# A change to a kernel

A Trainium2 kernel in Tile. Each change is traced through the code before it is run; then its result is given, and at the end why.

## The inputs

From the reference program:

~~~python
D_MODEL = 2048
BATCH = 1
SEQ = 256
DEPTH = 1
CHUNK = 64
PLE_DIM = 256
EPS = 1e-6
ATT_HEAD_DIM = 64
ATT_WIDTH = D_MODEL // 2
ATT_HEADS = ATT_WIDTH // ATT_HEAD_DIM
BAND_CHUNKS = 9
MAX_REL_DIST = 256
GLA_HEADS = 4
GLA_WIDTH = D_MODEL // 2
GLA_DV = GLA_WIDTH // GLA_HEADS
GLA_KEY_WIDTH = GLA_WIDTH // 2
GLA_DK = GLA_KEY_WIDTH // GLA_HEADS
GLA_GATE_RANK = 16
GLA_GATE_TAU = 16.0
MIX_WIDTH = ATT_WIDTH + GLA_WIDTH
IN_SPLITS = (ATT_WIDTH, ATT_WIDTH, ATT_WIDTH,
             GLA_KEY_WIDTH, GLA_KEY_WIDTH,
             GLA_WIDTH, GLA_WIDTH,
             GLA_GATE_RANK)
IN_PROJ_WIDTH = sum(IN_SPLITS)
D_FF = 5632
CONV_WIDTH = 3
HEAD_DIM = 128
ATTN_HEADS = 8
RET_HEADS = 8
ATTN_WIDTH = ATTN_HEADS * HEAD_DIM
RET_WIDTH = RET_HEADS * HEAD_DIM
MIX_WIDTH_2 = ATTN_WIDTH + RET_WIDTH
IN_COLS = 3 * ATTN_WIDTH + 4 * RET_WIDTH
D_FF_2 = -(-(8 * D_MODEL) // (3 * 256)) * 256
MOBA_BLOCK = 256
MOBA_TOPK = 3
MOBA_Q_CHUNK = 32
RET_CHUNK = 128
RMS_EPS = 1e-6
def setup_inputs(seed=0):
    out = dict(first_inputs(seed))
    for name, value in second_inputs(seed + 1).items():
        if name != "x":
            out[name + "_2"] = value
    return out
def setup_inputs(seed=0):
    import zlib
    import numpy as np
    out = dict(_drawn_inputs(seed))
    spreads = {}
    factors = {'b_ffn_conv': 3.295,
     'norm_ple_w': 5.771,
     'q_norm_2': 8.0,
     'k_norm_2': 8.0,
     'g_ret_2': 2.937,
     'g_ple_2': 22.1,
     'b_ple_gate_2': 200.0}
    for name, (base, spread) in spreads.items():
        noise = np.random.default_rng([zlib.crc32(name.encode()), seed]).standard_normal(out[name].shape)
        drawn = base * np.exp(spread * noise) if base else spread * noise
        out[name] = __import__('jax').numpy.asarray(drawn.astype(out[name].dtype))
    for name, factor in factors.items():
        out[name] = (out[name] * factor).astype(out[name].dtype)
    return out
~~~

## The kernel

This version passes the check below. Parts that the changes do not touch are left out, as marked.

~~~python
import numpy as np
import concourse.bass as bass
from concourse import mybir
F32 = mybir.dt.float32
F32R = mybir.dt.float32r
I32 = mybir.dt.int32
AF = mybir.ActivationFunctionType
ALU = mybir.AluOpType
PSUM = bass.MemoryType.PSUM
P = 128
T = 256
D = 2048
KT = D // P
FF = 5632
EPS = 1e-6
FMIN = float(np.finfo(np.float32).min)
NEG = -1e30
HALVES = ((0, 24), (24, 44))
def weight_plan():
    tiles = []
    def gemm(kts, chunks):
        for ch in chunks:
            for k in range(kts[0], kts[1], 2):
                tiles.append((k, ch))
    def cols(name, bounds):
        return [[(name, a, b)] for a, b in bounds]
    def even(name, lo, hi, step=512):
        return cols(name, [(c, c + step) for c in range(lo, hi, step)])
# ... lines 29 to 51 left out
def plan_offsets(tiles):
    out, off = [], 0
    for k, ch in tiles:
        w = sum(b - a for _, a, b in ch)
        out.append((off, w))
        off += P * 2 * w
    return out, off
VEC = [
# ... lines 60 to 64 left out
VOFF = {}
_o = 0
for _n, _w in VEC:
    VOFF[_n] = _o
    _o += _w
NV = _o
class Net:
    LOADS = 5
    AHEAD = 2
    def __init__(self, nc, tc, pools, ins, out):
        self.nc, self.tc = nc, tc
        self.sp, self.wp, self.ps = pools
        self.ins, self.out = ins, out
        self.plan = weight_plan()
        self.offs, _ = plan_offsets(self.plan)
        self.i = 0
        self.raw, self.H, self.L = {}, {}, {}
        self.ev, self.side = [], []
        self.done = set()
        self.nacc = 0
        self.forced = []
    def t(self, tag, shape, dt=F32, bufs=1, name=None):
        return self.sp.tile(shape, dt, tag=tag, name=name or tag, bufs=bufs)
    def psum(self, tag, bufs):
        return self.ps.tile([P, 512], F32, tag=tag, name=tag, bufs=bufs)
    def acc(self):
        return self.psum("acc", 4)
    def sc(self):
        return self.psum("sc", 2)
    def tr(self):
        return self.psum("tr", 1)
    def pv(self):
        return self.psum("pv", 1)
    def load(self, i):
        if i >= len(self.plan):
            return
        off, w = self.offs[i]
        r = self.wp.tile([P, 1024], F32, tag="raw", name="raw", bufs=5)
        self.nc.sync.dma_start(
            r[:, : 2 * w], self.ins["weights"][off : off + P * 2 * w].rearrange("(p f) -> p f", p=P))
        self.raw[i] = r
    def split(self, i):
        if i >= len(self.plan):
            return
        w2 = 2 * self.offs[i][1]
        r = self.raw.pop(i)
        h = self.wp.tile([P, 1024], F32R, tag="wh", name="wh", bufs=3)
        l = self.wp.tile([P, 1024], F32R, tag="wl", name="wl", bufs=3)
        self.nc.scalar.activation(h[:, :w2], r[:, :w2], AF.Copy)
        self.nc.vector.tensor_sub(l[:, :w2], r[:, :w2], h[:, :w2].bitcast(F32))
        self.H[i], self.L[i] = h, l
    def prime(self, n0, n1):
        for i in range(n0, n1):
            self.load(i)
    def slot(self):
        i = self.i
        self.i += 1
        self.load(i + self.LOADS)
        self.split(i + self.AHEAD)
        self.tick()
        return self.H.pop(i), self.L.pop(i), self.offs[i][1]
    def step(self, q, j=0):
        g = q[j]
        try:
            next(g)
        except StopIteration:
            q.remove(g)
    def tick(self):
        if self.ev:
            self.step(self.ev)
        if self.side:
            self.step(self.side)
    def need(self, key):
        n = 0
        while key not in self.done:
            n += 1
            assert n < 10000 and (self.ev or self.side), key
            self.tick()
        if n:
            self.forced.append((self.i, key, n))
    def wait(self, key):
        while key not in self.done:
            yield
    def begin_chunk(self):
        c = self.nacc
        self.nacc += 1
        if c >= 2:
            self.need(("acc", c - 2))
        return c, [self.acc(), self.acc()]
    def mm(self, out, lhsT, rhs, start, stop, **kw):
        self.nc.tensor.matmul(out, lhsT, rhs, start=start, stop=stop, skip_group_check=True, **kw)
    def prod_b(self, acts, acc, width=512):
# ... lines 157 to 172 left out
    def prod_a(self, acts, acc, width=512):
# ... lines 174 to 190 left out
    def chunk(self, kind, acts, evict, width=512):
        c, acc = self.begin_chunk()
        (self.prod_a if kind == "A" else self.prod_b)(acts, acc, width)
        def run():
            yield from evict(acc)
            self.done.add(("acc", c))
        self.ev.append(run())
    def v2(self, ap):
        return ap.rearrange("p (b t) -> p b t", b=2)
    def bc2(self, ap):
        return ap.unsqueeze(1).broadcast_to([P, 2, ap.shape[-1]])
    def col(self, name, j):
        o = VOFF[name] + j
        return self.vec[:, o : o + 1]
    def rsqrt(self, y, m, n):
        nc = self.nc
        sh = self.t("nsh", [P, 16], I32, bufs=2)[:, :n]
        tt = self.t("nt", [P, 16], F32, bufs=2)[:, :n]
        nc.vector.tensor_single_scalar(sh, m.bitcast(I32), 1, ALU.logical_shift_right)
        nc.vector.tensor_scalar(y.bitcast(I32), sh, -1.0, float(0x5F3759DF), ALU.mult, ALU.add)
        nc.vector.tensor_scalar(m, m, -0.5, None, ALU.mult)
        for _ in range(3):
            nc.vector.tensor_mul(tt, y, y)
            nc.vector.tensor_mul(tt, tt, m)
            nc.vector.scalar_tensor_tensor(y, tt, 1.5, y, ALU.add, ALU.mult)
    def hilo(self, R, j, src, scale):
        nc = self.nc
        hi, lo = R[:, j, 0, :], R[:, j, 1, :]
        nc.scalar.activation(hi, src, AF.Copy, scale=scale)
        nc.vector.scalar_tensor_tensor(lo, src, scale, hi.bitcast(F32), ALU.mult, ALU.subtract)
    def square_sum(self, src, sq, first):
        nc = self.nc
        if first:
            nc.scalar.activation(sq, src, AF.Square)
        else:
            s = self.t("tq", [P, 512], bufs=2)
            s = self.v2(s)
            nc.scalar.activation(s, src, AF.Square)
            nc.vector.tensor_add(sq, sq, s)
    def new_sq(self, tag="sq"):
        return self.v2(self.t(tag, [P, 512], bufs=1))
    def region(self, n, name):
        return self.t(f"R{n}", [P, 8, 2, T], F32R, name=name)
    def acts_of(self, regions, n, key):
        return [(regions[k // 8][:, k % 8, 0, :], regions[k // 8][:, k % 8, 1, :], (key, k)) for k in range(n)]
    def col_sums(self, sq):
        nc = self.nc
        s = self.t("ty", [P, 512], bufs=3)[:, :T]
        nc.vector.tensor_add(s, sq[:, 0, :], sq[:, 1, :])
        ss = self.pv()
        for t in range(2):
            self.mm(ss[:, t * P : t * P + P], s[:, t * P : t * P + P], self.ones, True, True)
        return ss[:, 0 : 2 * P : P]
    def spread(self, colv, dst):
        b = self.pv()
        for t in range(2):
            self.mm(b[:, t * P : t * P + P], colv[:, t : t + 1].broadcast_to([P, P]), self.ident, True, True)
        self.nc.scalar.activation(dst, b[:, :T], AF.Copy)
    def row_scale(self, sq, key):
        nc = self.nc
        rc = self.t("rc", [P, 2], bufs=3)
        rb = self.t("rb", [P, T], bufs=3)
        def run():
            ss = self.col_sums(sq)
            m = self.t("nm", [P, 16], bufs=2)[:, :2]
            nc.vector.tensor_scalar(m, ss, 1.0 / D, EPS, ALU.mult, ALU.add)
            self.rsqrt(rc, m, 2)
            yield
            self.spread(rc, rb)
            self.done.add(key)
            yield
        return rc, rb, run()
    def consts(self):
        nc, ins = self.nc, self.ins
        self.vec = self.t("vec", [P, NV])
        nc.scalar.dma_start(self.vec, ins["vec"])
        self.X = self.t("X", [P, KT, T])
        self.ident = self.t("ident", [P, P])
        self.ones = self.t("ones", [P, P])
        nc.gpsimd.memset(self.ones, 1.0)
    def late_consts(self):
        nc, ins = self.nc, self.ins
        nc.scalar.dma_start(self.ident, ins["ident"])
        self.gmask = self.t("gmask", [P, P], I32)
        nc.scalar.dma_start(self.gmask, ins["gmask"])
        self.up16 = self.t("up16", [16, 512])
        nc.scalar.dma_start(self.up16, ins["up16"])
    def build(self):
        nc = self.nc
        self.consts()
        R = [self.region(0, "h0a"), self.region(1, "h0b")]
        sq = self.new_sq()
        for q in range(8):
            nc.sync.dma_start(self.X[:, 2 * q : 2 * q + 2, :], self.ins["xT"][:, 2 * q : 2 * q + 2, :])
            if q < self.LOADS:
                self.load(q)
            if q == 1:
                self.late_consts()
        def first(q):
            for k in (2 * q, 2 * q + 1):
                self.hilo(R[k // 8], k % 8, self.X[:, k, :], self.col("norm_mix_w", k))
                self.done.add(("h", k))
        first(0)
        self.split(0)
        first(1)
        self.split(1)
        def rest():
            for q in range(2, 8):
                first(q)
                if q % 2:
                    yield
            for q in range(8):
                self.square_sum(self.X[:, 2 * q : 2 * q + 2, :], sq, q == 0)
                if q % 4 == 3:
                    yield
            yield from rs
            self.done.add("h_end")
        self.rc, self.rb, rs = self.row_scale(sq, "rs1")
        self.ev.append(rest())
        self.mix1(self.acts_of(R, KT, "h"))
        self.ffn(1)
        self.ple(1)
        self.mix2()
        self.ffn(2)
        self.ple(2)
        assert self.i == len(self.plan)
        while self.ev or self.side:
            self.tick()
    def mix1(self, acts):
        nc = self.nc
        rc, rb = self.rc, self.rb
# ... lines 322 to 324 left out
        vg = self.t("S8b", [P, 2, 1024], name="vg")
        R4 = self.t("R4", [P, 4, 4, T], name="gla")
        gq, gk, ga, gz = (R4[:, i] for i in range(4))
        glr = self.t("glr", [P, 2, 16])
        def scaled_b(dst, scale):
            def ev(acc):
                yield from self.wait("rs1")
                for b in range(2):
                    nc.vector.scalar_tensor_tensor(
                        dst[:, 2 * b : 2 * b + 2, :], self.v2(acc[b]), scale, self.bc2(rb), ALU.mult, ALU.mult)
                    yield
            return ev
        def scaled_a(dst, c0, w, key=None, extra=None):
            def ev(acc):
                yield from self.wait("rs1")
                for t in range(2):
                    nc.scalar.activation(dst[:, t, c0 : c0 + w], acc[t][:, :w], AF.Copy, scale=rc[:, t : t + 1])
                    if extra is not None:
                        nc.vector.tensor_scalar(extra[:, t, :], acc[t][:, w : w + 16], rc[:, t : t + 1], None, ALU.mult)
                    yield
                if key:
                    self.done.add(key)
            return ev
# ... lines 348 to 356 left out
        def start():
            yield from self.wait("va")
            yield from side
            self.done.add("att1")
        self.side.append(start())
        self.chunk("B", acts, scaled_b(gq, 128 ** -0.5))
        def evk(acc):
            yield from scaled_b(gk, 1.0)(acc)
            self.done.add("gk")
        self.chunk("B", acts, evk)
        self.chunk("A", acts, scaled_a(vg, 0, 512))
        self.chunk("A", acts, scaled_a(vg, 512, 512, "vg"))
        st = {}
        self.side.append(self.gla(gq, gk, ga, gz, glr, vg, st))
        def evr(c):
            def ev(acc):
                yield from self.wait(("go", 3))
                rg = ga.rearrange("p a t -> p (a t)").rearrange("p (a t) -> p a t", a=2)
                for t in range(2):
                    nc.scalar.activation(rg[:, t, :], acc[t], AF.Silu, scale=rc[:, t : t + 1])
                yield
                o, rs = st["o"], st["rs"]
                for h in range(2):
                    for t in range(2):
                        hh = 2 * c + h
                        seg = o[:, t, hh * 256 : hh * 256 + 256]
                        nc.vector.scalar_tensor_tensor(
                            seg, seg, rs[:, hh * 2 + t : hh * 2 + t + 1], rg[:, t, h * 256 : h * 256 + 256], ALU.mult, ALU.mult)
                yield
                if c == 0:
                    yield from self.wait("att1")
                    st["Y1"] = self.region(3, "y1b")
                for h in range(2):
                    hh = 2 * c + h
                    pt = self.sc()
                    for b in range(2):
                        for t in range(2):
                            nc.tensor.transpose(pt[:, b * T + t * P : b * T + t * P + P],
                                                o[:, t, hh * 256 + b * P : hh * 256 + b * P + P], self.ident)
                    for b in range(2):
                        self.hilo(st["Y1"], 2 * hh + b, pt[:, b * T : b * T + T], self.col("gla_norm_w", b))
                        self.done.add(("y", 8 + 2 * hh + b))
                    yield
# ... lines 400 to 403 left out
        c, acc = self.begin_chunk()
# ... lines 405 to 407 left out
    def out_proj(self, acts, c0, acc0, r0, regs, wname, key):
        R = [self.region(r, f"{key}{r}") for r in regs]
        sq = self.new_sq()
        self.hR, self.hkey = R, key
        self.rc, self.rb, rs = self.row_scale(sq, (key, "rs"))
        for c in range(4):
            if c == 0:
                n, acc = c0, acc0
            else:
                n, acc = self.begin_chunk()
            self.prod_b(acts, acc)
            self.ev.append(self.ev_resid(n, acc, c, R, sq, wname, key, rs))
    def ev_resid(self, n, acc, c, R, sq, wname, key, rs):
        nc = self.nc
        for q in range(2):
            k0 = 4 * c + 2 * q
            x = self.X[:, k0 : k0 + 2, :]
            nc.vector.tensor_add(x, x, self.v2(acc[q]))
            if q == 1:
                self.done.add(("acc", n))
            for k in (k0, k0 + 1):
                self.hilo(R[k // 8], k % 8, self.X[:, k, :], self.col(wname, k))
                self.done.add((key, k))
            self.square_sum(x, sq, k0 == 0)
            yield
        if c == 3:
            yield from rs
    def att1(self, qT, kT, va, Y0):
        nc = self.nc
        bias, Pm, PT, st = {}, {}, {}, {}
        def fetch(g):
            if g < 8:
                b = self.t("aB", [P, 2, T], bufs=2)
                nc.sync.dma_start(b, self.ins["bias"][:, 2 * g : 2 * g + 2, :])
                nc.gpsimd.memset(b[0:64, :, 192:256], FMIN)
                bias[g] = b
        def scores(h):
            if h % 2 == 0:
                fetch(h // 2 + 1)
            b = bias[h // 2][:, h % 2, :]
            hp, blk = slice((h % 2) * 64, (h % 2) * 64 + 64), h // 2
            s = self.sc()
            self.mm(s[:, 0:128], qT[hp, blk, 0:128], kT[hp, blk, 0:128], True, True)
            self.mm(s[:, 128:384], qT[hp, blk, 128:256], kT[hp, blk, :], True, True)
            self.softmax(h, s, [b[:, 128:256], b], FMIN, Pm)
        for g in range(1):
            fetch(g)
        for s in range(18):
# ... lines 456 to 467 left out
            yield
    def softmax(self, h, s, masks, floor, Pm, scale=(None, None)):
        nc = self.nc
        p = self.t("aP", [P, 384], bufs=2)
# ... lines 472 to 487 left out
    def turn(self, h, Pm, PT):
        nc = self.nc
        p = Pm.pop(h)
        t = self.tr()
        for i in range(3):
            nc.tensor.transpose(t[:, i * P : i * P + P], p[:, i * P : i * P + P], self.ident)
        o = self.t("aT", [P, 384], bufs=2)
        nc.scalar.activation(o, t[:, :384], AF.Copy)
        PT[h] = o
    def values(self, h, PT, v, out, cols):
        p = PT.pop(h)
        self.mm(out[:, 0:T], v[:, 0, cols], p[:, 0:256], True, False)
        self.mm(out[:, P:T], v[:, 1, cols], p[:, 256:384], False, True)
    def hilo_plain(self, R, j, src):
        nc = self.nc
        nc.scalar.activation(R[:, j, 0, :], src, AF.Copy)
        nc.vector.tensor_sub(R[:, j, 1, :], src, R[:, j, 0, :].bitcast(F32))
    def gla(self, gq, gk, ga, gz, glr, vg, st):
        nc = self.nc
        flat = lambda a: a.rearrange("p a t -> p (a t)")
        zf, af, qf, kf = flat(gz), flat(ga), flat(gq), flat(gk)
        reset = self.t("g4", [P, 1024], name="greset")
        nc.gpsimd.memset(reset, 1.0)
        nc.gpsimd.memset(reset.rearrange("p (c t) -> p c t", t=64)[:, :, 0:1], 0.0)
        pt = self.tr()
        for t in range(2):
            nc.tensor.transpose(pt[0:16, t * P : t * P + P], glr[:, t, :], self.ident)
        glT = self.t("glT", [16, T])
        nc.scalar.activation(glT, pt[0:16, :T], AF.Copy)
        yield
        for g in range(2):
            z = self.sc()
            for b in range(2):
                j = 2 * g + b
                self.mm(z[:, b * T : b * T + T], self.up16[:, j * P : j * P + P], glT, True, True)
                nc.vector.tensor_scalar(gz[:, j, :], z[:, b * T : b * T + T], self.col("b_gla_gate", j), None, ALU.add)
        yield
        nc.scalar.activation(af, zf, AF.Abs)
        nc.scalar.activation(af, af, AF.Exp, scale=-1.0)
        yield
        nc.scalar.activation(af, af, AF.Ln, bias=1.0)
        nc.vector.scalar_tensor_tensor(zf, zf, 0.0, af, ALU.min, ALU.subtract)
        yield
        nc.vector.tensor_tensor_scan(af, reset, zf, 0.0, ALU.mult, ALU.add)
        yield
        ge = self.t("g4", [P, 1024], name="ge")
        dec = self.t("gdec", [P, 16])
        ch = lambda a: a.rearrange("p (c t) -> p c t", t=64)
        nc.scalar.activation(ge, af, AF.Exp, scale=1.0 / 16)
        yield from self.wait("gk")
        nc.vector.tensor_mul(qf, qf, ge)
        nc.vector.tensor_copy(dec.unsqueeze(2), ch(ge)[:, :, 63:64])
        yield
        nc.vector.tensor_sub(ch(zf), ch(af)[:, :, 63:64].broadcast_to([P, 16, 64]), ch(af))
        nc.scalar.activation(ge, af, AF.Exp, scale=-1.0 / 16)
        nc.scalar.activation(zf, zf, AF.Exp, scale=1.0 / 16)
        yield
        nc.vector.tensor_mul(ge, ge, kf)
# ... lines 546 to 548 left out
        kinv = ge.rearrange("p (a t) -> p a t", a=4)
        yield from self.wait("vg")
        o = self.t("S8a", [P, 2, 1024], name="go")
        ss = self.t("gss", [P, 8])
        rs = self.t("grs", [P, 8])
        st["o"], st["rs"] = o, rs
        for h in range(4):
            hs = slice(h * 256, h * 256 + 256)
            am = self.t("gAm", [P, 2, P], bufs=2)
            nc.gpsimd.memset(am, 0.0)
            kt = self.tr()
            at = self.sc()
            for t in range(2):
                ts = slice(t * P, t * P + P)
                nc.tensor.transpose(kt[:, ts], gz[:, h, ts], self.ident)
                self.mm(at[:, ts], kinv[:, h, ts], gq[:, h, ts], True, True)
            ke = self.t("gke", [P, T], bufs=1)
            nc.scalar.activation(ke, kt[:, :T], AF.Copy)
            nc.vector.copy_predicated(am, self.bc2(self.gmask), self.v2(at[:, :T]))
            yield
            u0, u1 = self.sc(), self.tr()
            S = self.t("gS", [P, 3, T])
            for c in range(3):
                r = slice((c % 2) * 64, (c % 2) * 64 + 64)
                u = u1[:, :T] if c == 2 else u0[:, c * T : c * T + T]
                self.mm(u, ke[r, (c // 2) * P : (c // 2) * P + P], vg[r, c // 2, hs], True, True)
                if c == 0:
                    nc.vector.tensor_copy(S[:, 0, :], u)
                else:
                    nc.vector.scalar_tensor_tensor(S[:, c, :], S[:, c - 1, :], dec[:, 4 * h + c : 4 * h + c + 1], u, ALU.mult, ALU.add)
            yield
            po = self.sc()
            for t in range(2):
                ot = po[:, t * T : t * T + T]
                self.mm(ot, am[:, t, :], vg[:, t, hs], t == 0, False)
                for c in (2 * t, 2 * t + 1):
                    if c == 0:
                        continue
                    r = slice((c % 2) * 64, (c % 2) * 64 + 64)
                    self.mm(ot[r], gq[:, h, c * 64 : c * 64 + 64], S[:, c - 1, :], False, True)
                sq = self.t("tq", [P, 512], bufs=2)
                nc.scalar.activation(sq[:, :T], ot, AF.Square, accum_out=ss[:, 2 * h + t : 2 * h + t + 1])
                nc.vector.tensor_copy(o[:, t, hs], ot)
            yield
        m = self.t("nm", [P, 16], bufs=2)[:, :8]
        nc.vector.tensor_scalar(m, ss, 1.0 / 256, EPS, ALU.mult, ALU.add)
        self.rsqrt(rs, m, 8)
        self.done.add(("go", 3))
        yield
    def ffn(self, blk):
        nc = self.nc
        hk = self.hkey
        acts = self.acts_of(self.hR, KT, hk)
        regs = (2, 3, 4) if blk == 1 else (0, 1, 4)
        hn = (0, 1) if blk == 1 else (2, 3)
        rb, rskey = self.rb, (hk, "rs")
        key = f"p{blk}"
        for half, (a, b) in enumerate(HALVES):
            G = [self.region(r, f"g{blk}{half}{r}") for r in regs]
            gk = f"g{blk}{half}"
            for c in range(a // 2, b // 2):
                ev = self.ev_glu1 if blk == 1 else self.ev_glu2
                self.chunk("B", acts, ev(c, c - a // 2, G, gk, rb, rskey))
            gacts = self.acts_of(G, b - a, gk)
            if half:
                R = [self.region(r, f"hp{r}") for r in hn]
# ... lines 615 to 624 left out
    def ev_add(self, n, acc, c):
        for q in range(2):
            x = self.X[:, 4 * c + 2 * q : 4 * c + 2 * q + 2, :]
            self.nc.vector.tensor_add(x, x, self.v2(acc[q]))
            yield
        self.done.add(("acc", n))
    def put_g(self, G, gk, j, src):
        nc = self.nc
        R = G[j // 8]
        hi, lo = R[:, j % 8 : j % 8 + 2, 0, :], R[:, j % 8 : j % 8 + 2, 1, :]
        nc.scalar.activation(hi, src, AF.Copy)
        nc.vector.tensor_sub(lo, src, hi.bitcast(F32))
        self.done.add((gk, j))
        self.done.add((gk, j + 1))
    def ev_glu1(self, c, cl, G, gk, rb, rskey):
        nc = self.nc
        def ev(acc):
            yield from self.wait(rskey)
            ys = []
            for q in range(2):
                u = self.t("tU", [P, 2, T + 2], bufs=2)
                nc.gpsimd.memset(u[:, :, 0:2], 0.0)
                nc.vector.tensor_mul(u[:, :, 2 : T + 2], self.v2(acc[q]), self.bc2(rb))
                yield
                y = self.v2(self.t("ty", [P, 512], bufs=3))
                for b in range(2):
                    j = q * 44 + 2 * c + b
                    nc.scalar.activation(y[:, b, :], u[:, b, 0:T], AF.Identity, scale=self.col("cw0", j), bias=self.col("b_ffn_conv", j))
                    nc.vector.scalar_tensor_tensor(y[:, b, :], u[:, b, 1 : T + 1], self.col("cw1", j), y[:, b, :], ALU.mult, ALU.add)
                    nc.vector.scalar_tensor_tensor(y[:, b, :], u[:, b, 2 : T + 2], self.col("cw2", j), y[:, b, :], ALU.mult, ALU.add)
                ys.append(y)
                yield
            nc.scalar.activation(ys[0], ys[0], AF.Gelu_apprx_tanh)
            nc.vector.tensor_mul(ys[1], ys[0], ys[1])
            self.put_g(G, gk, 2 * cl, ys[1])
            yield
        return ev
    def ev_glu2(self, c, cl, G, gk, rb, rskey):
        nc = self.nc
        def ev(acc):
            yield from self.wait(rskey)
            g = self.v2(self.t("ty", [P, 512], bufs=3))
            nc.vector.tensor_mul(g, self.v2(acc[0]), self.bc2(rb))
            s = self.v2(self.t("ty", [P, 512], bufs=3))
            nc.vector.tensor_mul(s, self.v2(acc[1]), self.bc2(rb))
            yield
            nc.scalar.activation(g, g, AF.Silu)
            nc.vector.tensor_mul(s, s, g)
            yield
            self.put_g(G, gk, 2 * cl, s)
            yield
        return ev
    def ple(self, blk):
# ... lines 678 to 680 left out
        rb, rskey = self.rb, (hk, "rs")
# ... lines 682 to 692 left out
        for c in range(4):
# ... lines 694 to 696 left out
            def gate(acc=acc, sig=sig, c=c):
                yield from self.wait(rskey)
                for q in range(2):
                    s = self.v2(self.t("ty", [P, 512], bufs=3))
                    nc.vector.tensor_mul(s, self.v2(acc[q]), self.bc2(rb))
                    if blk == 1:
                        nc.scalar.activation(s, s, AF.Sigmoid)
                    else:
                        for b in range(2):
                            nc.scalar.activation(s[:, b, :], s[:, b, :], AF.Sigmoid, bias=self.col("b_ple_gate_2", 4 * c + 2 * q + b))
                    sig.append(s)
# ... lines 708 to 710 left out
            def both(acc=acc, sig=sig, c=c, pj=pj, n=n, gate=gate):
                yield from gate()
                self.done.add(("acc", n))
                yield
                yield from self.wait(("pj", blk, c))
                yield from self.ev_ple(blk, c, pj, sig, ex)
                self.done.add(("ple", blk, c))
            g = both()
            self.ev.append(g)
            self.prod_b(pacts, pj)
            self.done.add(("pj", blk, c))
        if blk == 1:
            self.ex = ex
    def ev_ple(self, blk, c, pj, sig, ex):
        nc = self.nc
        for q in range(2):
            k0 = 4 * c + 2 * q
            x = self.X[:, k0 : k0 + 2, :]
            s = sig[q]
            nc.vector.tensor_mul(s, s, self.v2(pj[q]))
            nc.vector.tensor_add(x, x, s)
            if blk == 2:
                nc.sync.dma_start(self.out[:, k0 : k0 + 2, :], x)
                continue
            self.square_sum(x, ex["sq"], k0 == 0)
            for k in (k0, k0 + 1):
                nc.vector.tensor_scalar(self.X[:, k, :], self.X[:, k, :], self.col("final_norm_w", k), None, ALU.mult)
                self.hilo(ex["R"][k // 8], k % 8, self.X[:, k, :], self.col("g_mix_2", k))
                self.done.add(("m2", k))
            yield
            self.square_sum(x, ex["sqw"], k0 == 0)
            yield
    def mix2(self):
        nc, ins = self.nc, self.ins
        ex = self.ex
        acts = self.acts_of(ex["R"], KT, "m2")
        rf = self.t("rc", [P, 2], bufs=3, name="rf")
        rfb = self.t("rb", [P, T], bufs=3, name="rfb")
        rc = self.t("rc", [P, 2], bufs=3, name="rc2")
        rb = self.t("rb", [P, T], bufs=3, name="rb2")
        r2 = self.t("r2", [P, 2])
        tabs = self.t("g4", [P, 4, 2, P], name="tabs")
        ropeA = self.t("tU", [P, 2, T + 2], bufs=2, name="ropeA").rearrange("p a t -> p (a t)")[:, :512].rearrange("p (s t d) -> p s t d", s=2, t=2)
        nc.scalar.dma_start(ropeA, ins["ropeA"])
        qk = self.t("aP", [P, 384], bufs=2, name="qkn")[:, :T].rearrange("p (a d) -> p a d", a=2)
        nc.scalar.dma_start(qk, ins["qkn"])
        tr_ = self.t("tabR", [P, 2, T])
        nc.scalar.dma_start(tr_, ins["ropeR"])
        mask = self.t("aB", [P, 2, T], bufs=2, name="cmask").rearrange("p a t -> p (a t)")[:, :T]
        nc.scalar.dma_start(mask, ins["cmask"])
        def prep():
            yield from self.wait(("ple", 1, 3))
            ss = self.col_sums(ex["sq"])
            m = self.t("nm", [P, 16], bufs=2)[:, :2]
            nc.vector.tensor_scalar(m, ss, 1.0 / D, EPS, ALU.mult, ALU.add)
            self.rsqrt(rf, m, 2)
            yield
            ss = self.col_sums(ex["sqw"])
            m = self.t("nm", [P, 16], bufs=2)[:, :2]
            nc.vector.tensor_mul(r2, rf, rf)
            nc.vector.scalar_tensor_tensor(m, ss, 1.0 / D, r2, ALU.mult, ALU.mult)
            nc.vector.tensor_scalar(m, m, EPS, None, ALU.add)
            self.rsqrt(rc, m, 2)
            nc.vector.tensor_mul(rc, rc, rf)
            nc.vector.tensor_mul(r2, rc, rc)
            nc.vector.tensor_scalar(r2, r2, 1.0 / P, None, ALU.mult)
            yield
            self.spread(rf, rfb)
            yield
            self.spread(rc, rb)
            self.done.add("rs2")
            for i in range(2):
                nc.vector.tensor_mul(tabs[:, 2 * i], ropeA[:, 0], self.bc2(qk[:, i, :]))
                for h in range(2):
                    a, b = slice(h * 64, h * 64 + 64), slice(64 - h * 64, 128 - h * 64)
                    nc.vector.tensor_mul(tabs[:, 2 * i + 1, :, a], ropeA[:, 1, :, a],
                                         qk[:, i, b].unsqueeze(1).broadcast_to([P, 2, 64]))
            yield
            for i in range(2):
                nc.vector.tensor_mul(tr_[:, i, :], tr_[:, i, :], rb)
            self.done.add("tabs")
            yield
            for j in range(8):
                x = self.X[:, 2 * j : 2 * j + 2, :]
                nc.vector.tensor_mul(x, x, self.bc2(rfb))
                yield
            self.done.add("x2")
        self.side.append(prep())
        R1 = self.t("R1", [P, 2, 8, T], name="aqk")
        R4 = self.t("R4", [P, 2, 8, T], name="rqk")
        rsq = self.t("rsq", [P, 2, 8])
        def ev_norm(c, which):
            def ev(acc):
                yield from self.wait("tabs")
                for t in range(2):
                    a4 = acc[t].rearrange("p (h d) -> p h d", h=4)
                    sq = self.t("tq", [P, 512], bufs=2)
                    nc.scalar.activation(sq, acc[t], AF.Square)
                    z = self.t("ty", [P, 512], bufs=3).rearrange("p (h d) -> p h d", h=4)
                    w = self.t("ty", [P, 512], bufs=3).rearrange("p (h d) -> p h d", h=4)
                    cs = tabs[:, 2 * which, t, :].unsqueeze(1).broadcast_to([P, 4, P])
                    nc.vector.tensor_mul(z, a4, cs)
                    for h in range(2):
                        a, b = slice(h * 64, h * 64 + 64), slice(64 - h * 64, 128 - h * 64)
                        sn = tabs[:, 2 * which + 1, t, a].unsqueeze(1).broadcast_to([P, 4, 64])
                        nc.vector.tensor_mul(w[:, :, a], a4[:, :, b], sn)
                    yield
                    ss = self.t("nm", [P, 16], bufs=2)[:, :4]
                    nc.vector.tensor_reduce(ss, sq.rearrange("p (h d) -> p h d", h=4), mybir.AxisListType.X, ALU.add)
                    nc.vector.tensor_scalar(ss, ss, r2[:, t : t + 1], EPS, ALU.mult, ALU.add)
                    rs = rsq[:, t, 4 * c : 4 * c + 4] if which == 0 else self.t("rsk", [P, 4])
                    self.rsqrt(rs, ss, 4)
                    nc.vector.tensor_scalar(rs, rs, rc[:, t : t + 1], 128 ** -0.5 if which == 0 else 1.0, ALU.mult, ALU.mult)
                    yield
                    nc.vector.tensor_add(z, z, w)
                    if which:
                        nc.vector.tensor_mul(z, z, rs.unsqueeze(2).broadcast_to([P, 4, P]))
                    yield
                    pt = self.sc()
                    for h in range(4):
                        nc.tensor.transpose(pt[:, h * P : h * P + P], z[:, h, :], self.ident)
                    nc.scalar.activation(R1[:, which, 4 * c : 4 * c + 4, t * P : t * P + P],
                                         pt.rearrange("p (h d) -> p h d", h=4), AF.Copy)
                    yield
            return ev
        def ev_a(dst, c0, key=None):
            def ev(acc):
                yield from self.wait("rs2")
                for t in range(2):
                    nc.scalar.activation(dst[:, t, c0 : c0 + 512], acc[t], AF.Copy, scale=rc[:, t : t + 1])
                    yield
                if key:
                    self.done.add(key)
            return ev
        def ev_rope(c, which):
            def ev(acc):
                yield from self.wait("tabs")
                for q in range(2):
                    a2 = self.v2(acc[q])
                    z = R4[:, which, 4 * c + 2 * q : 4 * c + 2 * q + 2, :]
                    w = self.v2(self.t("ty", [P, 512], bufs=3))
                    nc.vector.tensor_mul(z, a2, self.bc2(tr_[:, 0, :]))
                    for h in range(2):
                        a, b = slice(h * 64, h * 64 + 64), slice(64 - h * 64, 128 - h * 64)
                        nc.vector.tensor_mul(w[a], a2[b], tr_[b, 1, :].unsqueeze(1).broadcast_to([64, 2, T]))
                    yield
                    nc.vector.tensor_add(z, z, w)
                    yield
# ... lines 859 to 867 left out
        def att():
            yield from self.wait("av")
            yield from self.att2(R1, av, rsq, mask, Y0)
            self.done.add("att2")
        self.side.append(att())
        for c in range(2):
            self.chunk("B", acts, ev_rope(c, 0))
# ... lines 875 to 880 left out
        def ret():
            yield from self.wait("rv")
            yield from self.ret2(R4, rv, st)
        self.side.append(ret())
        def evg(c):
            def ev(acc):
                if c == 0:
                    yield from self.wait("att2")
                rg = self.t("g4", [P, 2, 512], name="rg")
                for t in range(2):
                    nc.scalar.activation(rg[:, t, :], acc[t], AF.Silu, scale=rc[:, t : t + 1])
                yield
                yield from self.wait(("ro", c))
                o, rs = st["o"], st["rs"]
                for h in range(4):
                    hh = 4 * c + h
                    for t in range(2):
                        seg = o[:, t, hh * P : hh * P + P]
                        nc.vector.scalar_tensor_tensor(seg, seg, rs[:, hh * 2 + t : hh * 2 + t + 1],
                                                       rg[:, t, h * P : h * P + P], ALU.mult, ALU.mult)
                    if h % 2:
                        yield
                if c == 0:
                    st["Y1"] = self.region(1, "y2b")
                for g in range(2):
                    pt = self.sc()
                    for h in range(2):
                        hh = 4 * c + 2 * g + h
                        for t in range(2):
                            nc.tensor.transpose(pt[:, h * T + t * P : h * T + t * P + P], o[:, t, hh * P : hh * P + P], self.ident)
                    for h in range(2):
                        hh = 4 * c + 2 * g + h
                        self.hilo(st["Y1"], hh, pt[:, h * T : h * T + T], self.col("g_ret_2", hh))
                        self.done.add(("z", 8 + hh))
                    yield
# ... lines 916 to 919 left out
        c, acc = self.begin_chunk()
# ... lines 921 to 923 left out
        self.out_proj(acts_y, c, acc, 0, (2, 3), "g_ffn_2", "f2")
    def att2(self, R1, av, rsq, mask, Y0):
        Pm, PT = {}, {}
        for s in range(10):
# ... lines 928 to 946 left out
        ss = self.t("gss2", [P, 16])
        rs = self.t("grs2", [P, 16])
        st["o"], st["rs"] = o, rs
        sT, po = {}, None
        def decayed(h):
            dk = self.t("dk", [P, 384], bufs=2)
            nc.sync.dma_start(dk, self.ins["decay"][:, h, :])
            q, k = R4[:, 0, h], R4[:, 1, h]
            s = self.sc()
            self.mm(s[:, 0:256], k[:, 0:128], q[:, :], True, True)
            self.mm(s[:, 256:384], k[:, 128:256], q[:, 128:256], True, True)
            d = self.t("aP", [P, 384], bufs=2, name="sT")
            nc.vector.tensor_mul(d, s[:, :384], dk)
            sT[h] = d
# ... lines 961 to 986 left out
def tables():
# ... lines 988 to 991 left out
    def cs(inv):
        ang = (pos[:, None] * inv[None, :]).astype(np.float64)
        return np.cos(ang).astype(f), np.sin(ang).astype(f)
    ca, sa = cs(inv_a)
    C = np.concatenate([ca, ca], 1)
    S = np.concatenate([-sa, sa], 1)
# ... lines 998 to 1019 left out
    flat = np.empty(total, np.float32)
    for (k, ch), (off, w) in zip(plan, offs):
        dst = flat[off : off + P * 2 * w].reshape(P, 2, w)
# ... lines 1023 to 1035 left out
    def up(a, n):
        return a.T.reshape(n, P, a.shape[0]).transpose(1, 0, 2)
# ... lines 1038 to 1045 left out
def body(nc, tc, ins, out):
    with tc.tile_pool(name="sp", bufs=1) as sp, tc.tile_pool(name="wp", bufs=1) as wp, \
            tc.tile_pool(name="ps", bufs=1, space=PSUM) as ps:
        with tc.manual_schedule():
            net = Net(nc, tc, (sp, wp, ps), ins, out)
            net.build()
    return net
def kernel(**inputs):
# ... lines 1054 to 1058 left out
    ins = {n: nc.dram_tensor(n, a.shape, mybir.dt.from_np(a.dtype), kind="ExternalInput").ap() for n, a in arrays.items()}
    out = nc.dram_tensor("out", (P, KT, T), F32, kind="ExternalOutput").ap()
# ... lines 1061 to 1066 left out
~~~

## The check

Each version is built for the chip and then run in the instruction-level simulator with its race detector on. The run must end, and the outputs must be finite and agree with the reference within bounds. A version can fail by a data race, a semaphore race, a deadlock, NaN or inf, wrong values, a read of memory that it has not written, or a refusal by the build. The simulator fills memory that was never written with NaN and refuses most reads of bytes that still belong to an earlier tile. Tile gives a tile its slot at its first write; tiles of one tag take their slots in the order in which the code first writes them, while other ready work may be reordered; a deadlock over slots is found when the kernel is built. The race detector takes semaphore waits and drains, with what follows from them, as order. Queue order serves between TensorE's matmuls and transposes, except in the row-tile case below; on another engine it does not order a compute instruction's write after an earlier compute instruction's read, whatever the distance. It also counts as data races, when nothing orders them, two engines on one PSUM bank and 32-partition quadrant, reads included; two matmuls from different row tiles of one tiling mode into one bank and quadrant; and two Pool instructions in which different Q7 cores both read or both write the same 16 partitions, the cores being counted from each operand's start partition. A wait on an engine's compute instruction covers its earlier compute instructions. Most reads of SBUF or PSUM bytes last written under another tensor's name are refused, padding included.

## Change 1, to the kernel above

~~~diff
--- before.py
+++ after.py
@@ -70,7 +70,7 @@
 NV = _o
 class Net:
     LOADS = 5
-    AHEAD = 2
+    AHEAD = 3
     def __init__(self, nc, tc, pools, ins, out):
         self.nc, self.tc = nc, tc
         self.sp, self.wp, self.ps = pools
@@ -108,8 +108,8 @@
             return
         w2 = 2 * self.offs[i][1]
         r = self.raw.pop(i)
-        h = self.wp.tile([P, 1024], F32R, tag="wh", name="wh", bufs=3)
-        l = self.wp.tile([P, 1024], F32R, tag="wl", name="wl", bufs=3)
+        h = self.wp.tile([P, 1024], F32R, tag="wh", name="wh", bufs=4)
+        l = self.wp.tile([P, 1024], F32R, tag="wl", name="wl", bufs=4)
         self.nc.scalar.activation(h[:, :w2], r[:, :w2], AF.Copy)
         self.nc.vector.tensor_sub(l[:, :w2], r[:, :w2], h[:, :w2].bitcast(F32))
         self.H[i], self.L[i] = h, l
@@ -248,13 +248,15 @@
         self.nc.scalar.activation(dst, b[:, :T], AF.Copy)
     def row_scale(self, sq, key):
         nc = self.nc
-        rc = self.t("rc", [P, 2], bufs=3)
-        rb = self.t("rb", [P, T], bufs=3)
+        rc = self.t("rc", [P, 2], bufs=2)
+        rb = self.t("rb", [P, T], bufs=2)
         def run():
+            yield
             ss = self.col_sums(sq)
             m = self.t("nm", [P, 16], bufs=2)[:, :2]
             nc.vector.tensor_scalar(m, ss, 1.0 / D, EPS, ALU.mult, ALU.add)
             self.rsqrt(rc, m, 2)
+            yield
             yield
             self.spread(rc, rb)
             self.done.add(key)
@@ -273,8 +275,6 @@
         nc.scalar.dma_start(self.ident, ins["ident"])
         self.gmask = self.t("gmask", [P, P], I32)
         nc.scalar.dma_start(self.gmask, ins["gmask"])
-        self.up16 = self.t("up16", [16, 512])
-        nc.scalar.dma_start(self.up16, ins["up16"])
     def build(self):
         nc = self.nc
         self.consts()
@@ -293,7 +293,8 @@
         first(0)
         self.split(0)
         first(1)
-        self.split(1)
+        for i in range(1, self.AHEAD):
+            self.split(i)
         def rest():
             for q in range(2, 8):
                 first(q)
@@ -383,6 +384,7 @@
                         nc.vector.scalar_tensor_tensor(
                             seg, seg, rs[:, hh * 2 + t : hh * 2 + t + 1], rg[:, t, h * 256 : h * 256 + 256], ALU.mult, ALU.mult)
                 yield
+                yield
                 if c == 0:
                     yield from self.wait("att1")
                     st["Y1"] = self.region(3, "y1b")
@@ -428,6 +430,8 @@
             for k in (k0, k0 + 1):
                 self.hilo(R[k // 8], k % 8, self.X[:, k, :], self.col(wname, k))
                 self.done.add((key, k))
+                if k == k0:
+                    yield
             self.square_sum(x, sq, k0 == 0)
             yield
         if c == 3:
@@ -506,20 +510,22 @@
         nc = self.nc
         flat = lambda a: a.rearrange("p a t -> p (a t)")
         zf, af, qf, kf = flat(gz), flat(ga), flat(gq), flat(gk)
+        up16 = self.t("ty", [P, 512], bufs=3, name="up16")[0:16]
+        nc.scalar.dma_start(up16, self.ins["up16"])
         reset = self.t("g4", [P, 1024], name="greset")
         nc.gpsimd.memset(reset, 1.0)
         nc.gpsimd.memset(reset.rearrange("p (c t) -> p c t", t=64)[:, :, 0:1], 0.0)
         pt = self.tr()
         for t in range(2):
             nc.tensor.transpose(pt[0:16, t * P : t * P + P], glr[:, t, :], self.ident)
-        glT = self.t("glT", [16, T])
+        glT = self.t("gke", [P, T], name="glT")[0:16]
         nc.scalar.activation(glT, pt[0:16, :T], AF.Copy)
         yield
         for g in range(2):
             z = self.sc()
             for b in range(2):
                 j = 2 * g + b
-                self.mm(z[:, b * T : b * T + T], self.up16[:, j * P : j * P + P], glT, True, True)
+                self.mm(z[:, b * T : b * T + T], up16[:, j * P : j * P + P], glT, True, True)
                 nc.vector.tensor_scalar(gz[:, j, :], z[:, b * T : b * T + T], self.col("b_gla_gate", j), None, ALU.add)
         yield
         nc.scalar.activation(af, zf, AF.Abs)
@@ -552,9 +558,9 @@
         ss = self.t("gss", [P, 8])
         rs = self.t("grs", [P, 8])
         st["o"], st["rs"] = o, rs
-        for h in range(4):
-            hs = slice(h * 256, h * 256 + 256)
-            am = self.t("gAm", [P, 2, P], bufs=2)
+        ams, kes, Ss = {}, {}, {}
+        def first(h):
+            am = ams[h] = self.v2(self.t("dk", [P, 384], bufs=2, name="gAm")[:, :T])
             nc.gpsimd.memset(am, 0.0)
             kt = self.tr()
             at = self.sc()
@@ -562,33 +568,46 @@
                 ts = slice(t * P, t * P + P)
                 nc.tensor.transpose(kt[:, ts], gz[:, h, ts], self.ident)
                 self.mm(at[:, ts], kinv[:, h, ts], gq[:, h, ts], True, True)
-            ke = self.t("gke", [P, T], bufs=1)
+            ke = kes[h] = self.t("gke", [P, T], bufs=1)
             nc.scalar.activation(ke, kt[:, :T], AF.Copy)
             nc.vector.copy_predicated(am, self.bc2(self.gmask), self.v2(at[:, :T]))
-            yield
-            u0, u1 = self.sc(), self.tr()
-            S = self.t("gS", [P, 3, T])
+        def second(h):
+            hs = slice(h * 256, h * 256 + 256)
+            ke = kes.pop(h)
+            u0, u1 = self.pv(), self.tr()
+            S = Ss[h] = self.t("gS", [P, 3, T])
             for c in range(3):
                 r = slice((c % 2) * 64, (c % 2) * 64 + 64)
                 u = u1[:, :T] if c == 2 else u0[:, c * T : c * T + T]
                 self.mm(u, ke[r, (c // 2) * P : (c // 2) * P + P], vg[r, c // 2, hs], True, True)
+            for c in range(3):
+                u = u1[:, :T] if c == 2 else u0[:, c * T : c * T + T]
                 if c == 0:
-                    nc.vector.tensor_copy(S[:, 0, :], u)
+                    nc.scalar.activation(S[:, 0, :], u, AF.Copy)
                 else:
                     nc.vector.scalar_tensor_tensor(S[:, c, :], S[:, c - 1, :], dec[:, 4 * h + c : 4 * h + c + 1], u, ALU.mult, ALU.add)
-            yield
+        def third(h):
+            hs = slice(h * 256, h * 256 + 256)
+            am, S = ams.pop(h), Ss.pop(h)
             po = self.sc()
             for t in range(2):
+                self.mm(po[:, t * T : t * T + T], am[:, t, :], vg[:, t, hs], t == 0, False)
+            for c in (1, 2, 3):
+                r = slice((c % 2) * 64, (c % 2) * 64 + 64)
+                ot = po[:, (c // 2) * T : (c // 2) * T + T]
+                self.mm(ot[r], gq[:, h, c * 64 : c * 64 + 64], S[:, c - 1, :], False, True)
+            for t in range(2):
                 ot = po[:, t * T : t * T + T]
-                self.mm(ot, am[:, t, :], vg[:, t, hs], t == 0, False)
-                for c in (2 * t, 2 * t + 1):
-                    if c == 0:
-                        continue
-                    r = slice((c % 2) * 64, (c % 2) * 64 + 64)
-                    self.mm(ot[r], gq[:, h, c * 64 : c * 64 + 64], S[:, c - 1, :], False, True)
                 sq = self.t("tq", [P, 512], bufs=2)
                 nc.scalar.activation(sq[:, :T], ot, AF.Square, accum_out=ss[:, 2 * h + t : 2 * h + t + 1])
                 nc.vector.tensor_copy(o[:, t, hs], ot)
+        for s in range(6):
+            if s >= 2:
+                third(s - 2)
+            if 1 <= s < 5:
+                second(s - 1)
+            if s < 4:
+                first(s)
             yield
         m = self.t("nm", [P, 16], bufs=2)[:, :8]
         nc.vector.tensor_scalar(m, ss, 1.0 / 256, EPS, ALU.mult, ALU.add)
@@ -732,7 +751,9 @@
             if blk == 2:
                 nc.sync.dma_start(self.out[:, k0 : k0 + 2, :], x)
                 continue
+            yield
             self.square_sum(x, ex["sq"], k0 == 0)
+            yield
             for k in (k0, k0 + 1):
                 nc.vector.tensor_scalar(self.X[:, k, :], self.X[:, k, :], self.col("final_norm_w", k), None, ALU.mult)
                 self.hilo(ex["R"][k // 8], k % 8, self.X[:, k, :], self.col("g_mix_2", k))
@@ -744,22 +765,24 @@
         nc, ins = self.nc, self.ins
         ex = self.ex
         acts = self.acts_of(ex["R"], KT, "m2")
-        rf = self.t("rc", [P, 2], bufs=3, name="rf")
-        rfb = self.t("rb", [P, T], bufs=3, name="rfb")
-        rc = self.t("rc", [P, 2], bufs=3, name="rc2")
-        rb = self.t("rb", [P, T], bufs=3, name="rb2")
+        rf = self.t("rc", [P, 2], bufs=2, name="rf")
+        rfb = self.t("rb", [P, T], bufs=2, name="rfb")
+        sc = {}
         r2 = self.t("r2", [P, 2])
         tabs = self.t("g4", [P, 4, 2, P], name="tabs")
         ropeA = self.t("tU", [P, 2, T + 2], bufs=2, name="ropeA").rearrange("p a t -> p (a t)")[:, :512].rearrange("p (s t d) -> p s t d", s=2, t=2)
         nc.scalar.dma_start(ropeA, ins["ropeA"])
         qk = self.t("aP", [P, 384], bufs=2, name="qkn")[:, :T].rearrange("p (a d) -> p a d", a=2)
         nc.scalar.dma_start(qk, ins["qkn"])
-        tr_ = self.t("tabR", [P, 2, T])
+        tr_ = self.t("gS", [P, 3, T], name="tabR")[:, 0:2, :]
         nc.scalar.dma_start(tr_, ins["ropeR"])
         mask = self.t("aB", [P, 2, T], bufs=2, name="cmask").rearrange("p a t -> p (a t)")[:, :T]
         nc.scalar.dma_start(mask, ins["cmask"])
         def prep():
             yield from self.wait(("ple", 1, 3))
+            rc = sc["c"] = self.t("rc", [P, 2], bufs=2, name="rc2")
+            rb = self.t("rb", [P, T], bufs=2, name="rb2")
+            yield
             ss = self.col_sums(ex["sq"])
             m = self.t("nm", [P, 16], bufs=2)[:, :2]
             nc.vector.tensor_scalar(m, ss, 1.0 / D, EPS, ALU.mult, ALU.add)
@@ -802,6 +825,8 @@
         def ev_norm(c, which):
             def ev(acc):
                 yield from self.wait("tabs")
+                zs, sqs = [], []
+                ss = self.t("rss", [P, 2, 4])
                 for t in range(2):
                     a4 = acc[t].rearrange("p (h d) -> p h d", h=4)
                     sq = self.t("tq", [P, 512], bufs=2)
@@ -815,20 +840,26 @@
                         sn = tabs[:, 2 * which + 1, t, a].unsqueeze(1).broadcast_to([P, 4, 64])
                         nc.vector.tensor_mul(w[:, :, a], a4[:, :, b], sn)
                     yield
-                    ss = self.t("nm", [P, 16], bufs=2)[:, :4]
-                    nc.vector.tensor_reduce(ss, sq.rearrange("p (h d) -> p h d", h=4), mybir.AxisListType.X, ALU.add)
-                    nc.vector.tensor_scalar(ss, ss, r2[:, t : t + 1], EPS, ALU.mult, ALU.add)
-                    rs = rsq[:, t, 4 * c : 4 * c + 4] if which == 0 else self.t("rsk", [P, 4])
-                    self.rsqrt(rs, ss, 4)
-                    nc.vector.tensor_scalar(rs, rs, rc[:, t : t + 1], 128 ** -0.5 if which == 0 else 1.0, ALU.mult, ALU.mult)
-                    yield
                     nc.vector.tensor_add(z, z, w)
+                    nc.vector.tensor_reduce(ss[:, t, :], sq.rearrange("p (h d) -> p h d", h=4), mybir.AxisListType.X, ALU.add)
+                    nc.vector.tensor_scalar(ss[:, t, :], ss[:, t, :], r2[:, t : t + 1], EPS, ALU.mult, ALU.add)
+                    zs.append(z)
+                    yield
+                rs = self.t("rsk", [P, 2, 4])
+                flat = lambda a: a.rearrange("p a b -> p (a b)")
+                self.rsqrt(flat(rs), flat(ss), 8)
+                for t in range(2):
+                    dst = rsq[:, t, 4 * c : 4 * c + 4] if which == 0 else rs[:, t, :]
+                    nc.vector.tensor_scalar(dst, rs[:, t, :], sc["c"][:, t : t + 1], 128 ** -0.5 if which == 0 else 1.0, ALU.mult, ALU.mult)
+                yield
+                for t in range(2):
                     if which:
-                        nc.vector.tensor_mul(z, z, rs.unsqueeze(2).broadcast_to([P, 4, P]))
-                    yield
+                        nc.vector.tensor_mul(zs[t], zs[t], rs[:, t, :].unsqueeze(2).broadcast_to([P, 4, P]))
+                yield
+                for t in range(2):
                     pt = self.sc()
                     for h in range(4):
-                        nc.tensor.transpose(pt[:, h * P : h * P + P], z[:, h, :], self.ident)
+                        nc.tensor.transpose(pt[:, h * P : h * P + P], zs[t][:, h, :], self.ident)
                     nc.scalar.activation(R1[:, which, 4 * c : 4 * c + 4, t * P : t * P + P],
                                          pt.rearrange("p (h d) -> p h d", h=4), AF.Copy)
                     yield
@@ -837,7 +868,7 @@
             def ev(acc):
                 yield from self.wait("rs2")
                 for t in range(2):
-                    nc.scalar.activation(dst[:, t, c0 : c0 + 512], acc[t], AF.Copy, scale=rc[:, t : t + 1])
+                    nc.scalar.activation(dst[:, t, c0 : c0 + 512], acc[t], AF.Copy, scale=sc["c"][:, t : t + 1])
                     yield
                 if key:
                     self.done.add(key)
@@ -888,7 +919,7 @@
                     yield from self.wait("att2")
                 rg = self.t("g4", [P, 2, 512], name="rg")
                 for t in range(2):
-                    nc.scalar.activation(rg[:, t, :], acc[t], AF.Silu, scale=rc[:, t : t + 1])
+                    nc.scalar.activation(rg[:, t, :], acc[t], AF.Silu, scale=sc["c"][:, t : t + 1])
                 yield
                 yield from self.wait(("ro", c))
                 o, rs = st["o"], st["rs"]
~~~

### Trace

1. Hunks in order.
- `AHEAD` 2 to 3; `wh` and `wl` go from 3 to 4 slots of 4 KiB per partition.
- `row_scale`: tags `rc` and `rb` go from 3 to 2 slots, with two more yields.
- `up16` leaves `late_consts` and becomes a `ty` tile loaded in `gla`.
- `build` splits weight tiles 1 and 2.
- Extra yields in `evr`, `ev_resid` and `ev_ple`.
- `glT` moves to tag `gke` (1 slot).
- The head loop of `gla` becomes `first`, `second`, `third`, pipelined over `s`. `am` moves to tag `dk` and `u0` from `sc` to `pv`. The three state matmuls are now issued together, and the `po` matmuls are regrouped.
- `mix2`: `rc2` and `rb2` are created in `prep`, and `tr_` moves to tag `gS`.
- `ev_norm` batches both `t`, with a new tile `rss` [P,2,4] and `rsk` enlarged from [P,4] to [P,2,4].
- `ev_a` and `evg` read `sc["c"]`.

2. Weight pipeline. `slot` i calls `load(i+5)`, then `split(i+3)`. At i=0, raw tiles 0 to 4 are loaded and 0 to 2 are split, so raw 3, 4 and 5 are live against 5 slots. At i=10, `wh` tiles 10 to 13 are live: four tiles in 4 slots. Tile 13 takes the slot of tile 9, whose matmuls were issued before. At the end, `if i >= len(self.plan): return` covers both calls. The slot counts match.

3. SBUF, per partition. Added: 8192 bytes for `wh` and `wl`, about 48 for `rss` and `rsk`. Removed: `up16` 2048, `glT` 1024, `gAm` 2048, `tabR` 2048, one `rb` slot 1024, one `rc` slot: about 8200. The net change is a few dozen bytes; the total cannot be formed with lines left out. PSUM stays at `acc` 4, `sc` 2, `tr` 1, `pv` 1, which is 8 banks.

4. `second(h)`, run by hand, with `u0` the single `pv` bank.
- c=0: `r` = 0:64, output `u0[:, 0:256]`, operands `ke[0:64, 0:128]` and `vg[0:64, 0, hs]`.
- c=1: `r` = 64:128, output `u0[:, 256:512]`, operands `ke[64:128, 0:128]` and `vg[64:128, 0, hs]`.
- c=2: `r` = 0:64, output `u1[:, :256]`, the `tr` bank.
All three have K=64 and M=128, so they share one tiling mode. The Trainium skill, "TensorE: Matmul & The Clock Gate", states that the row position of a tile follows the start partition of `lhsT` and `rhs`. So c=0 is row tile 0 and c=1 is row tile 64. Both write partitions 0 to 127 of bank `u0`, all four quadrants.

5. What ordered c=0 and c=1 in the passing code? There `nc.vector.tensor_copy(S[:, 0, :], u)` stood between them. That VectorE read of `u0` waited on matmul c=0, and matmul c=1, writing the bank VectorE was reading, was serialized behind it by Tile's same-bank tracking between engines. That gave a semaphore chain from matmul 0 through the copy to matmul 1.

6. Does the chain survive? The new code issues the three `self.mm(u, ...)` calls in one loop, with no yield and no other engine's instruction between them. The first reader, `nc.scalar.activation(S[:, 0, :], u, AF.Copy)`, is in the second loop, after all three. Matmul c=1 needs `ke`, written by ScalarE in `first(h)` one step earlier, and `vg`; neither wait follows from matmul c=0. Its columns are disjoint from those of c=0, so no data dependency exists either. Between two TensorE instructions Tile gives queue order only, and the check does not accept queue order across row tiles. The Trainium skill, "PSUM — Partial Sum Buffer", says different row tiles may not access one bank at the same time and that software must synchronize them; it reports a collision measured for this case. The unordered pair first appears at s=1, h=0, and again for h=1, 2 and 3. This is a PSUM bank conflict that the detector counts as a data race on every schedule.

7. `third(h)`. The matmuls are `am[:,0]` with start into columns 0:256, then `am[:,1]` without start into 256:512, whose bits the first one cleared, so it overwrites. Then c=1 adds into `po[64:128, 0:256]`, c=2 into `po[0:64, 256:512]`, c=3 into `po[64:128, 256:512]`. All operands start at partition 0 with K=128, so only column tiles differ, and each target has its bits set by an `am` matmul. The Square and the copy read one bank from two engines in turn, which Tile serializes. The sums are right.

8. Slot order in the pipelined loop, which runs `third`, `second`, `first` per step. `gke` has 1 slot: `ke(0)` follows `glT`, last read by the gate matmuls, and `ke(s)` is written after `second(s-1)` has read `ke(s-1)`. `gS` has 1 slot: `S(s-1)` is written after `third(s-2)` has read `S(s-2)`. `dk` has 2 slots: at s=2, `third(0)` reads `am(0)` before `first(2)` writes `am(2)`; `nc.gpsimd.memset(am, 0.0)` writes all 256 columns later read. `tr`: `u1` is read in `second` before `kt` is written. At s=5 only `third(3)` runs. No cycle among these lines. Whether `att1` holds a `pv` tile across yields lies in lines left out; `tick` steps only `side[0]`, so `gla` starts after the `att1` generator has ended.

9. `up16` is written by DMA on partitions 0 to 15 under its own name and read at `up16[:, j*P : j*P+P]` one yield later. `tr_` is loaded in `mix2`, after every `S` has been read, and only its written planes 0:2 are read.

10. `rc` and `rb` with 2 slots. First writes of `rc` run rs1, first `out_proj`, `rf`, `rc2`. `rc2` takes the slot of the `out_proj` tile, last read in `spread`. `rb2` takes the slot of the `out_proj` `rb`, last read in `gate` of `ple(1)`; `self.wait(("ple", 1, 3))` precedes the write. The second `out_proj` reuses the slots of `rf` and `rfb`, whose readers are in `prep`. Uses in `ffn` and `ple` are partly left out.

11. `ev_norm` and `ty` with 3 slots. Allocation is z0, w0, z1, w1. `nc.vector.tensor_add(z, z, w)` for t=0 is the last read of w0 and comes before w1 is written, so w1 takes that slot while z0 and z1 stay live. `prep` has finished its `ty` use before it sets `"tabs"`. `ss` and `rs` are fully written for both `t` before `rsqrt` and the scaling read them. `sc["c"]` is set before `"rs2"` and `"tabs"` are added. The values match the old formula.

12. Weighing. No build refusal or slot deadlock shows in the printed lines; space is nearly neutral, though its total is unknown, and the shifted yields could interact with lines left out. Those remain only possible. The pair in step 6 is certain, and it comes in the first block, at head 0 of `gla`. The forecast is a data race: two matmuls from row tiles 0 and 64 into the `u0` bank with nothing ordering them.

Verdict before the run: it fails with a data race (chance of passing: 7 in 100).

### Result

The version failed with a data race.

~~~text
PsumBankConflict: PSUM bank conflict (core 0): PE WRITE(pv_3024) and the earlier PE WRITE(pv_3024) both use PSUM bank 4, partitions 0-31, and nothing orders them: the earlier instruction is PE instruction #1879 and engine PE is only synchronized with PE instructions through #1865. PSUM collision: two Tensor Engine matmuls from different row tiles (stationary operands at SBUF partitions 0 and 64, tiling mode 64x128) write the same PSUM bank quadrant (partitions 0-127 and 0-127) without ordering. The PE array runs different row tiles of one tiling mode concurrently; on trn2 this is NRT error 1004 (PSUM_COLLISION) at 4 or more fp32 columns per matmul and silently wrong sums at 1-2 columns.
Prior Instruction I-3027 :  PE Matmult wait:S[Activation_49]>=200 out=[dt.float32@pv_3024_set:[[512, 128], [1, 256]]] in=[dt.float32@vg_120_set:[[2048, 64], [1, 256]], dt.float32@gke_3003_set:[[256, 64], [1, 128]]] start_tensor_calc=True stop_tensor_calc=True tile_size=(64, 128) tile_position=(0, 0) 
Current Instruction I-3028 :  PE Matmult out=[dt.float32@pv_3024_set+256:[[512, 128], [1, 256]]] in=[dt.float32@vg_120_set+131072:[[2048, 64], [1, 256]], dt.float32@gke_3003_set+16384:[[256, 64], [1, 128]]] start_tensor_calc=True stop_tensor_calc=True tile_size=(64, 128) tile_position=(64, 0)  update:S[PE_49]+=2
~~~

## Trying a fix

Steps 4 to 6 found it: I-3027 is c=0 at tile_position (0, 0), I-3028 is c=1 at (64, 0), both in pv_3024, bank 4, with PE known only through #1865 against #1879. The repair tried here keeps row tiles 0 and 64 out of one bank.

~~~diff
--- before.py
+++ after.py
@@ -579,8 +579,8 @@
             for c in range(3):
                 r = slice((c % 2) * 64, (c % 2) * 64 + 64)
-                u = u1[:, :T] if c == 2 else u0[:, c * T : c * T + T]
+                u = u1[:, :T] if c == 1 else u0[:, (c // 2) * T : (c // 2) * T + T]
                 self.mm(u, ke[r, (c // 2) * P : (c // 2) * P + P], vg[r, c // 2, hs], True, True)
             for c in range(3):
-                u = u1[:, :T] if c == 2 else u0[:, c * T : c * T + T]
+                u = u1[:, :T] if c == 1 else u0[:, (c // 2) * T : (c // 2) * T + T]
                 if c == 0:
                     nc.scalar.activation(S[:, 0, :], u, AF.Copy)
~~~

Matmuls c=0 and c=2 both come from row tile 0 and now share u0, where queue order serves; c=1, row tile 64, has u1 alone. The c=2 start clears only bits, so the finished c=0 data stay. Columns remain disjoint and the bank count stays 8. Both loops use the same mapping, and u1 is still read before the next kt. The remaining risk is a fault hidden behind this one, in left-out users of shortened tags or the added yields. Chance of passing: 85 in 100.

The patched version passed the check.

The run confirms that the patched version passes the check in the simulator; it was not run on a chip. The patch cures the fault: c=0 and c=2, from one row tile, share `u0`, and c=1 writes `u1`. It adds no wait between the matmuls, keeps their grouping and gives up no part of the change. The printed lines show no other place to mend, and no other hunk was tested alone.

## Why change 1 failed

Two matmuls from different row tiles of one tiling mode may not write one bank and quadrant unsynchronized. The rule goes by bank and quadrant, so disjoint columns do not help. The check and the Trainium skill, "PSUM — Partial Sum Buffer", state this alike, and queue order does not serve. Before the change, the VectorE `tensor_copy` between c=0 and c=1 supplied the order.

On a chip the fault would likely show: that page reports error 1004 at four or more fp32 columns, and these matmuls write 256 (this kernel on a chip: not run).

The trace in hindsight. Steps 4, 5 and 6 decided it and hold. Step 10's list of `rc` first writes is likely one short: in `ffn`, `key = f"p{blk}"` and the `hp` regions point to another `row_scale` in the left-out lines, whose slots `rc2` and `rb2` would then take. The message also bears out head 0: I-3027 reads `vg_120_set` from column 0, and the offset 131072 of I-3028 is 64 rows of 2048, again column 0, where `hs` starts only for h=0.

Step 3 could not form the SBUF total, and steps 8 and 10 rested partly on left-out lines of `att1`, `ffn` and `ple`. The build succeeded, which settles space and slot deadlock. The patched version differs from the failing one only in the banks and columns chosen in `second`, so the `third` regrouping, the shared tags, the two-slot `rc` and `rb`, `ev_norm` and the added yields passed together in the simulator. The trace named no second fault, and none showed.

To carry over. When a change groups matmuls that evictions used to separate, list each matmul's operand start partition and output bank. Matmuls from different row tiles of one tiling mode that write one bank and quadrant conflict when nothing orders them; separate PSUM tiles, or a semaphore chain or an explicit drain between them, cure it.
